# A change to a kernel

A Trainium2 kernel in Tile. Each change is traced through the code before it is run; then its result is given, and at the end why.

## The inputs

From the reference program:

~~~python
D_MODEL = 1024
BATCH = 1
SEQ = 1024
DEPTH = 2
GRID_W = 64
CTX_LEN = 256
HEAD_DIM = 64
ROPE_THETA = 10000.0
EPS = 1e-6
ATTN_SCALE = HEAD_DIM ** -0.5
Q_BLOCK = 128
ATT_WIDTH = D_MODEL // 2
ATT_HEADS = ATT_WIDTH // HEAD_DIM
ATT_KV_HEADS = ATT_HEADS // 4
ATT_GROUP = ATT_HEADS // ATT_KV_HEADS
ATT_KV_WIDTH = ATT_KV_HEADS * HEAD_DIM
POOL_WINDOWS = (2, 4, 8, 16)
POOL_WIDTH = D_MODEL // 4
POOL_GROUP_DIM = POOL_WIDTH // len(POOL_WINDOWS)
NA_WIDTH = D_MODEL // 4
NA_HEADS = NA_WIDTH // HEAD_DIM
NA_KH_MAX = 8
NA_KW = 16
MIX_WIDTH = ATT_WIDTH + POOL_WIDTH + NA_WIDTH
IN_SPLITS = (ATT_WIDTH, ATT_KV_WIDTH, ATT_KV_WIDTH, ATT_WIDTH,
             POOL_WIDTH, POOL_WIDTH,
             NA_WIDTH, NA_WIDTH, NA_WIDTH, NA_WIDTH)
IN_OFFSETS = tuple(int(o) for o in np.cumsum((0,) + IN_SPLITS))
IN_WIDTH = IN_OFFSETS[-1]
SPLIT_POINTS = IN_OFFSETS[1:-1]
kernel_name = "hybrid_parallel_heads_diffusion_block"
_drawn_inputs = setup_inputs
def setup_inputs(seed: int = 0) -> dict:
    key = jax.random.key(seed)
    ks = jax.random.split(key, 16)
    f32 = jnp.float32
    n = lambda k, shape: jax.random.normal(k, shape, f32)
    return {
        "x": n(ks[0], (BATCH, SEQ, D_MODEL)),
        "c": n(ks[1], (BATCH, D_MODEL)),
        "ctx": n(ks[2], (BATCH, CTX_LEN, D_MODEL)),
        "c_ctx": n(ks[3], (D_MODEL,)),
        "norm_gain": 1.0 + 0.02 * n(ks[4], (DEPTH, D_MODEL)),
        "w_mod": 0.5 * D_MODEL ** -0.5 * n(ks[5], (DEPTH, D_MODEL, 3 * D_MODEL)),
        "b_mod": 0.02 * n(ks[6], (DEPTH, 3 * D_MODEL)),
        "w_in": D_MODEL ** -0.5 * n(ks[7], (DEPTH, D_MODEL, IN_WIDTH)),
        "att_q_gain": 1.0 + 0.02 * n(ks[8], (DEPTH, HEAD_DIM)),
        "att_k_gain": 1.0 + 0.02 * n(ks[9], (DEPTH, HEAD_DIM)),
        "pool_w": POOL_GROUP_DIM ** -0.5 * n(ks[10], (DEPTH, len(POOL_WINDOWS), POOL_GROUP_DIM, POOL_GROUP_DIM)),
        "pool_scale": 1.0 + 0.02 * n(ks[11], (DEPTH, POOL_WIDTH)),
        "na_q_gain": 1.0 + 0.02 * n(ks[12], (DEPTH, HEAD_DIM)),
        "na_k_gain": 1.0 + 0.02 * n(ks[13], (DEPTH, HEAD_DIM)),
        "na_rpb": 0.1 * n(ks[14], (DEPTH, NA_HEADS, 2 * NA_KH_MAX - 1, 2 * NA_KW - 1)),
        "w_out": MIX_WIDTH ** -0.5 * n(ks[15], (DEPTH, MIX_WIDTH, D_MODEL)),
    }
def setup_inputs(seed=0):
    import zlib
    import numpy as np
    out = dict(_drawn_inputs(seed))
    spreads = {}
    factors = {'ctx': 5.203,
     'norm_gain': 8.0,
     'b_mod': 4.77,
     'att_q_gain': 8.0,
     'att_k_gain': 8.0,
     'pool_scale': 8.0,
     'na_q_gain': 8.0,
     'na_k_gain': 8.0,
     'na_rpb': 28.187}
    for name, (base, spread) in spreads.items():
        noise = np.random.default_rng([zlib.crc32(name.encode()), seed]).standard_normal(out[name].shape)
        drawn = base * np.exp(spread * noise) if base else spread * noise
        out[name] = __import__('jax').numpy.asarray(drawn.astype(out[name].dtype))
    for name, factor in factors.items():
        out[name] = (out[name] * factor).astype(out[name].dtype)
    return out
~~~

## The kernel

This version passes the check below. Parts that the changes do not touch are left out, as marked.

~~~python
from contextlib import ExitStack
import concourse.bass as bass
import concourse.tile as tile
from concourse import mybir
from concourse._compat import with_exitstack
F32 = mybir.dt.float32
F32R = mybir.dt.float32r
BF16 = mybir.dt.bfloat16
AF = mybir.ActivationFunctionType
ALU = mybir.AluOpType
AX = mybir.AxisListType
PSUM = bass.MemoryType.PSUM
DRAM = bass.MemoryType.DRAM
P = 128
D = 1024
SEQ = 1024
CTX = 256
NT = SEQ + CTX
DEPTH = 2
KT = D // P
NTL = SEQ // P
NTT = NT // P
HD = 64
EPS = 1e-6
NEG = -1e30
PB = 7
QB = 6
GA_AHEAD = 8
C_AQ, C_AK, C_AG, C_BZ, C_NQ, C_NV, C_NG = 0, 512, 768, 1280, 1792, 2304, 2560
POOL_W = (2, 4, 8, 16)
RPB_PAD = 64
RPB_H = 15 * 31
RPB_S = 2 * RPB_PAD + DEPTH * 4 * RPB_H
def na_keys(j):
    if j < 2:
        return 0, 4, 6 - 2 * j
    if j < 6:
        return j - 2, 5, None
    return 4, 4, 14 - 2 * j
class _Env:
    pass
class _Lag:
    def __init__(self):
        self.q = []
    def later(self, k, fn):
        self.q.append((k, fn))
    def tick(self):
        due = [fn for k, fn in self.q if k <= 0]
        self.q = [(k - 1, fn) for k, fn in self.q if k > 0]
        for fn in due:
            fn()
    def flush(self):
        while self.q:
            self.tick()
@with_exitstack
def hybrid_block_kernel(
    ctx: ExitStack,
    tc: tile.TileContext,
    x, c, ctx_in, c_ctx, norm_gain, w_mod, b_mod, w_in, att_q_gain, att_k_gain,
    pool_w, pool_scale, na_q_gain, na_k_gain, na_rpb, w_out,
    k_ident, k_cos, k_sin, k_mask, k_edge, k_sel,
    out,
):
    nc = tc.nc
    PE, ACT, DVE, POOL, SP = nc.tensor, nc.scalar, nc.vector, nc.gpsimd, nc.sync
    def pool(name, bufs=1, space=None, side=None):
        kw = {}
        if space is not None:
            kw["space"] = space
        if space is not DRAM:
            kw["reuse_waits"] = "tile"
        if side is not None:
            kw["side"] = side
        return tc.tile_pool(name=name, bufs=bufs, **kw)
    ACT.preload_act_table_set("natural_log_exp_and_others")
    ctx.enter_context(tc.manual_schedule(engines={mybir.EngineType.PE}))
    dram = ctx.enter_context(pool("dram", 1, DRAM))
    const = ctx.enter_context(pool("const"))
    small = ctx.enter_context(pool("small", 4))
    pss = ctx.enter_context(pool("pss", 1, PSUM))
    ps_b = [pss.tile([P, 512], F32, name=f"ps_b{i}") for i in range(3)]
    ps_c = pss.tile([P, 512], F32, name="ps_c")
    wide = _Env()
    wide.n, wide.b = 0, 0
    wide.px = ctx.enter_context(ExitStack())
    def use_banks(kind):
        wide.px.close()
        wp_ = wide.px.enter_context(pool(f"psw{wide.b}_{wide.n}", 1, PSUM))
        n, w = (4, 512) if kind == "one" else (2, 1024)
        wide.t = [wp_.tile([P, w], F32, name=f"ps_w{i}") for i in range(n)]
    def ps_wide(name):
        wide.n += 1
        return wide.t[wide.n % len(wide.t)]
    ps_pair = ps_bank = ps_wide
    def ps_one(name):
        wide.b += 1
        return ps_b[wide.b % 3]
    def ps_acc(name):
        return ps_c
    def dt_(shape, name, dt=F32):
        return dram.tile(shape, dt, name=name)
    modd = [dt_([2, 3 * D], f"modd{l}") for l in range(DEPTH)]
    rpbd = dt_([64, RPB_S], "rpbd")
    xs = dt_([NTT, P, D], "xs")
    qad = dt_([4, 2, P, NT], "qad")
    kad = dt_([1, 2, P, NT], "kad")
    qnd = dt_([2, 2, P, NT], "qnd")
    knd = dt_([2, 2, P, NT], "knd")
    agd = dt_([4, P, SEQ], "agd")
    agc = dt_([2, P, 512], "agc")
    ngd = dt_([NTT, P, 256], "ngd")
    upd = dt_([2, P, NT], "upd")
    ident = const.tile([P, P], F32, name="ident")
    SP.dma_start(out=ident, in_=k_ident)
    ones = const.tile([P, 64], F32, name="ones")
    DVE.memset(ones, 1.0)
    onec = const.tile([P, 1], F32, name="onec")
    DVE.memset(onec, 1.0)
    cmask = const.tile([P, 64], F32, name="cmask")
    SP.dma_start(out=cmask, in_=k_mask)
    edge = const.tile([P, 2, 16], F32, name="edge")
    gcol = const.tile([P, 4, DEPTH], F32, name="gcol")
    def load_gains():
        for i, g in enumerate((na_k_gain, att_k_gain, att_q_gain, na_q_gain)):
            for hf in range(2):
                SP.dma_start(out=gcol[hf * 64:(hf + 1) * 64, i, :], in_=g.rearrange("l d -> d l"))
        DVE.tensor_scalar(out=gcol[:, 2:4], in0=gcol[:, 2:4], scalar1=0.125, scalar2=None, op0=ALU.mult)
    hh = const.tile([P, KT, NT], F32R, name="hh")
    hl = const.tile([P, KT, NT], F32R, name="hl")
    cvec = const.tile([P, KT, 2], F32, name="cvec")
    acol = const.tile([P, DEPTH, 2, KT], F32, name="acol")
    bcol = const.tile([P, DEPTH, 2, KT], F32, name="bcol")
    nbcol = const.tile([P, DEPTH, 2, KT], F32, name="nbcol")
    def rsqrt(v, n, tag):
        t = small.tile([P, n], F32, tag=tag + "t", name="rs_t")
        y = small.tile([P, n], F32, tag=tag + "y", name="rs_y")
        a = small.tile([P, n], F32, tag=tag + "a", name="rs_a")
        ACT.activation(out=t, in_=v, func=AF.Ln)
        ACT.activation(out=y, in_=t, func=AF.Exp, scale=-0.5)
        DVE.tensor_tensor(out=a, in0=y, in1=y, op=ALU.mult)
        DVE.scalar_tensor_tensor(out=a, in0=a, scalar=-0.5, in1=v, op0=ALU.mult, op1=ALU.mult)
        DVE.scalar_tensor_tensor(out=y, in0=a, scalar=1.5, in1=y, op0=ALU.add, op1=ALU.mult)
        return y
    def sigmoid(dst, src):
        ACT.activation(out=dst, in_=src, func=AF.Exp, scale=-1.0)
        ACT.activation(out=dst, in_=dst, func=AF.Ln, bias=onec)
        ACT.activation(out=dst, in_=dst, func=AF.Exp, scale=-1.0)
    def mod_part(l, c0, wpool, wbufs):
        st = _Env()
        def step(k):
            if k == 0:
                st.b = wpool.tile([P, 256], F32, name="bmod")
# ... lines 153 to 156 left out
            t = wpool.tile([P, D], F32, name="wmod", bufs=wbufs)
# ... lines 158 to 161 left out
            if k == KT - 1:
                m = wpool.tile([P, 256], F32, name="msb")
                for n in range(4):
                    r = slice(32 * n, 32 * n + 2)
                    DVE.tensor_tensor(out=m[r], in0=st.ps[r, 0:256], in1=st.b[r], op=ALU.add)
                    SP.dma_start(out=modd[l][:, c0 + n * 256:c0 + (n + 1) * 256], in_=m[r])
        return [lambda k=k: step(k) for k in range(KT)]
    def mod_cols(l):
        g = small.tile([P, KT], F32, tag="gcol", name="gcol")
        SP.dma_start(out=g, in_=norm_gain[l].rearrange("(k p) -> p k", p=P))
        for v in range(2):
            SP.dma_start(out=bcol[:, l, v, :], in_=modd[l][v, 0:D].rearrange("(k p) -> p k", p=P))
            s = small.tile([P, KT], F32, tag="scol", name="scol")
            SP.dma_start(out=s, in_=modd[l][v, D:2 * D].rearrange("(k p) -> p k", p=P))
            DVE.scalar_tensor_tensor(out=acol[:, l, v, :], in0=s, scalar=1.0, in1=g, op0=ALU.add, op1=ALU.mult)
            DVE.tensor_scalar(out=nbcol[:, l, v, :], in0=bcol[:, l, v, :], scalar1=-1.0, scalar2=None, op0=ALU.mult)
    def rows3(t):
        return t.rearrange("p (k c) -> p k c", c=P)
    def h_norm(n, hp=None):
        ss = small.tile([P, 4], F32, tag="lnss", name="lnss")
        xts, outs = [], []
        def add(xt):
            o = rows3(hp.tile([P, D], F32, name="xn", bufs=4)) if hp else hl[:, :, NTL * P:(NTL + 1) * P]
            i = len(xts)
            xts.append(xt)
            outs.append(o if hp else xt)
            ACT.activation(out=o, in_=xt, func=AF.Square, accum_out=ss[:, i:i + 1])
        def done():
            vv = small.tile([P, 4], F32, tag="lnv", name="lnv")
            DVE.tensor_scalar(out=vv[:, :n], in0=ss[:, :n], scalar1=1.0 / D, scalar2=EPS, op0=ALU.mult, op1=ALU.add)
            y = rsqrt(vv[:, :n], n, "ln")
            for i, xt in enumerate(xts):
                DVE.tensor_scalar(out=outs[i], in0=xt, scalar1=y[:, i:i + 1], scalar2=None, op0=ALU.mult)
            return outs
        return add, done
    def h_norm_all(xts):
        add, done = h_norm(len(xts))
        for xt in xts:
            add(xt)
        return done()
    def h_steps(l, t0, xns, hp, tname="htmp"):
# ... lines 203 to 205 left out
        def step(k):
            ps = ps_one("ps_ht")
            for i in range(n):
                PE.transpose(ps[:, i * P:(i + 1) * P], xns[i][:, k, :], ident)
            a, b, nb = acol[:, l, v, k:k + 1], bcol[:, l, v, k:k + 1], nbcol[:, l, v, k:k + 1]
            dst = hh[:, k, t0 * P:t0 * P + w]
            ACT.activation(out=dst, in_=ps[:, :w], func=AF.Identity, scale=a, bias=b)
            tmp = hp.tile([P, 512], F32, name=tname, bufs=2)
            POOL.tensor_scalar(out=tmp[:, :w], in0=dst.bitcast(F32), scalar1=1.0, scalar2=nb, op0=ALU.mult, op1=ALU.add)
            DVE.scalar_tensor_tensor(out=hl[:, k, t0 * P:t0 * P + w], in0=ps[:, :w], scalar=a, in1=tmp[:, :w],
                                     op0=ALU.mult, op1=ALU.subtract)
        return [lambda k=k: step(k) for k in range(KT)]
    def x_rows(t):
        return x[0, t * P:(t + 1) * P, :] if t < NTL else ctx_in[0, (t - NTL) * P:(t - NTL + 1) * P, :]
    def split_w(pair, raw, cols):
        ACT.activation(out=pair[0][:, cols], in_=raw, func=AF.Copy)
        DVE.tensor_tensor(out=pair[1][:, cols], in0=raw, in1=pair[0][:, cols].bitcast(F32), op=ALU.subtract)
    CHUNKS = ((0, 4), (4, 4), (8, 2))
# ... lines 224 to 230 left out
    def load_x(t0, n, tiles):
        for i, xt in enumerate(tiles):
            SP.dma_start(out=xt, in_=rows3(x_rows(t0 + i)))
        return tiles
    x0 = load_x(0, 4, [rows3(pm.tile([P, D], F32, name="xt", bufs=8)) for _ in range(4)])
    vrow = pm.tile([40, P], F32, name="vrow")
# ... lines 237 to 239 left out
    sel = pm.tile([P, 2], F32, name="sel")
    SP.dma_start(out=sel, in_=k_sel)
    def mod_load(j):
        blk = stg.tile([P, KT, 256], F32, name="wmod", bufs=4)
        for i in range(2):
            SP.dma_start(out=blk[:, :, i * P:(i + 1) * P],
                         in_=w_mod[0, :, i * D + j * P:i * D + (j + 1) * P].rearrange("(k p) c -> p k c", p=P))
        return blk
    def mod_rows(blk):
        ps = ps_acc("ps_mod")
        for k in range(KT):
            g = k % 4 * 32
            PE.matmul(ps[g:g + 32, 0:256], csel[:, k, :], blk[:, k, :], start=(k < 4), stop=(k >= 4))
        m = pm.tile([P, 256], F32, name="mrows", bufs=2)
        ACT.activation(out=m, in_=ps[:, 0:256], func=AF.Copy)
        return m
    def mod_set(j, m):
        ps = ps_one("ps_sel")
        for i in range(2):
            PE.matmul(ps[:, 2 * i:2 * i + 2], m[:, i * P:(i + 1) * P], sel, start=True, stop=True)
        DVE.tensor_scalar(out=acol[:, 0, :, j], in0=ps[:, 2:4], scalar1=vcol[:, 32 + j:33 + j], scalar2=vcol[:, 16 + j:17 + j],
                          op0=ALU.add, op1=ALU.mult)
        DVE.tensor_scalar(out=bcol[:, 0, :, j], in0=ps[:, 0:2], scalar1=vcol[:, 24 + j:25 + j], scalar2=None, op0=ALU.add)
        DVE.tensor_scalar(out=nbcol[:, 0, :, j], in0=bcol[:, 0, :, j], scalar1=-1.0, scalar2=None, op0=ALU.mult)
    blocks = [mod_load(0)]
    ps = ps_one("ps_v")
    PE.transpose(ps[:, 0:40], vrow, ident[0:40, 0:40])
    vcol = pm.tile([P, 40], F32, name="vcol")
    DVE.tensor_copy(vcol, ps[:, 0:40])
    DVE.tensor_scalar(out=vcol[:, 32:40], in0=vcol[:, 32:40], scalar1=1.0, scalar2=None, op0=ALU.add)
    csig = pm.tile([P, 16], F32, name="csig")
# ... lines 271 to 273 left out
    csel = pm.tile([P, KT, 32], F32, name="csel")
# ... lines 275 to 277 left out
    def emit_bias(kz):
        z = kz.tile([64, RPB_PAD], F32, name="rpbz")
        DVE.memset(z, 0.0)
        SP.dma_start(out=rpbd[:, 0:RPB_PAD], in_=z)
        SP.dma_start(out=rpbd[:, RPB_S - RPB_PAD:], in_=z)
        SP.dma_start(out=rpbd[:, RPB_PAD:RPB_S - RPB_PAD],
                     in_=na_rpb.rearrange("l h a b -> (l h a b)").unsqueeze(0).to_broadcast([64, DEPTH * 4 * RPB_H]))
    def head(src, h, kind, cols):
        return src[h // 2, kind, h % 2 * 64:(h % 2 + 1) * 64, cols]
    def load_parts(t, src, h, cols, top=0):
        for kind in range(2):
            i = kind ^ top
            SP.dma_start(out=t[i * 64:(i + 1) * 64].bitcast(F32), in_=head(src, h, kind, cols))
    for l in range(DEPTH):
# ... lines 292 to 302 left out
        def fill(n=1):
            for _ in range(n):
                if todo:
                    todo.pop(0)()
        def load_w_tile(cols, k):
            wh = wp.tile([P, 512], F32R, name="wh", bufs=9)
            wl = wp.tile([P, 512], F32R, name="wl", bufs=9)
            raw = wp.tile([P, 512], F32, name="wraw", bufs=4)
            o = 0
            for c0, w in cols:
                SP.dma_start(out=raw[:, o:o + w], in_=w_in[l, k * P:(k + 1) * P, c0:c0 + w])
                o += w
            split_w((wh, wl), raw[:, :o], slice(0, o))
            return wh, wl
        def load_w(cols):
            return [load_w_tile(cols, k) for k in range(KT)]
        def proj_tok(W, t, n, off=0):
            ps = ps_bank("ps_tok")
            ts_ = slice(t * P, (t + 1) * P)
            for k in range(KT):
                wh, wl = W[k]
                a, b = hh[:, k, ts_], hl[:, k, ts_]
                PE.matmul(ps[:, :n], a, wh[:, off:off + n], start=(k == 0), stop=False)
                PE.matmul(ps[:, :n], a, wl[:, off:off + n], start=False, stop=False)
                PE.matmul(ps[:, :n], b, wh[:, off:off + n], start=False, stop=(k == KT - 1))
            return ps
        def feat_step(ps, W, k, f, t0, n):
            wh, wl = W[k]
            fs, ts_ = slice(f * P, (f + 1) * P), slice(t0, t0 + n)
            PE.matmul(ps[:, :n], wh[:, fs], hh[:, k, ts_], start=(k == 0), stop=False)
            PE.matmul(ps[:, :n], wh[:, fs], hl[:, k, ts_], start=False, stop=False)
            PE.matmul(ps[:, :n], wl[:, fs], hh[:, k, ts_], start=False, stop=(k == KT - 1))
        def proj_feat(W, f, t0, n, bank=None):
            ps = (bank or ps_bank)("ps_feat")
            for k in range(KT):
                feat_step(ps, W, k, f, t0, n)
            return ps
        def silu_to(dst, ps, n, s=None):
            s = s or wp.tile([P, 512], F32, name="sig", bufs=2)
            sigmoid(s[:, :n], ps)
            DVE.tensor_tensor(out=dst, in0=ps, in1=s[:, :n], op=ALU.mult)
        ntok = SEQ if last else NT
        L = ntok + (24 if last else 32)
        streams = [(0, 8, SEQ)] + ([] if last else [(SEQ, 24 + SEQ, CTX)])
        def pool_mix(f):
            z = zt[:, f]
            sa = pb.tile([P, NT + 32], F32, name="sa", tag="sa")
            sb = pb.tile([P, NT + 32], F32, name="sb", tag="sb")
            pl = pb.tile([P, NT], F32, name="pl")
# ... lines 352 to 366 left out
        def pool_out(f, pl):
            wbd = pb.tile([P, P], F32, name="wbd", bufs=2)
# ... lines 369 to 371 left out
            psc = pb.tile([P, 1], F32, name="psc", bufs=2)
            SP.dma_start(out=psc, in_=pool_scale[l, f * P:(f + 1) * P].unsqueeze(1))
            for t0, n in chunks:
                ps = ps_one("ps_pb")
                PE.matmul(ps[:, :n], wbd, pl[:, t0:t0 + n], start=True, stop=True)
                DVE.scalar_tensor_tensor(out=ub[:, f, t0:t0 + n], in0=ps[:, :n], scalar=psc, in1=ub[:, f, t0:t0 + n],
                                         op0=ALU.mult, op1=ALU.mult)
                SP.dma_start(out=upd[f, :, t0:t0 + n], in_=ub[:, f, t0:t0 + n])
        def pool_in(f, t0, n, ps):
            if f < 2:
                o = t0 + (8 if t0 < SEQ else 24)
                ACT.activation(out=zt[:, f, o:o + n], in_=ps[:, :n], func=AF.Copy)
            else:
                silu_to(ub[:, f - 2, t0:t0 + n], ps[:, :n], n)
        if l:
            W = early_w + [load_w_tile([(C_BZ, 512)], k) for k in range(2, KT)]
# ... lines 388 to 403 left out
        else:
            W = []
            banks = [ps_bank("ps_feat") for _ in range(4)]
            rows = None
            x1 = [rows3(pm.tile([P, D], F32, name="xt", bufs=8)) for _ in range(4)]
            for j in range(KT + 4):
# ... lines 410 to 425 left out
                if j == KT:
                    SP.dma_start(out=edge, in_=k_edge)
                    x2 = load_x(NTL, 2, [rows3(pm.tile([P, D], F32, name="xt", bufs=8)) for _ in range(2)])
# ... lines 429 to 439 left out
        if l:
            av = lp.tile([P, NTT, 128], F32, name="av")
        nv = lp.tile([P, NTT, 256], F32, name="nv")
        if not l:
            av = lp.tile([P, NTT, 128], F32, name="av")
# ... lines 445 to 447 left out
        zt = pb.tile([P, 2, NT + 32], F32, name="zt")
        ub = pb.tile([P, 2, NT], F32, name="ub")
        DVE.memset(zt[:, :, 0:8], 0.0)
        DVE.memset(zt[:, :, 8 + SEQ:24 + SEQ], 0.0)
        if not last:
            DVE.memset(zt[:, :, 24 + NT:32 + NT], 0.0)
        for f in range(2):
            pool_in(f, 0, 512, banks[f])
# ... lines 456 to 458 left out
        for t0, n in chunks[1:2]:
            for f in range(4):
                pool_in(f, t0, n, proj_feat(W, f, t0, n, ps_one if l or f == 3 else None))
                fill(3)
        for t0, n in chunks[2:]:
# ... lines 464 to 471 left out
        if l == 0:
# ... lines 473 to 475 left out
            for c0 in (0, D, 2 * D):
                todo += mod_part(1, c0, modp, 2)
            todo.append(lambda: mod_cols(1))
        pb = pbx.enter_context(pool(f"pc{l}", side=left))
        if l == 0:
            emit_bias(pb)
        pl = pool_mix(0)
        W = load_w([(C_NG, 256)])
        if l == 0:
            load_gains()
        for t in range(ntq):
            ps = proj_tok(W, t, 256)
            g = wp.tile([P, 512], F32, name="gate", bufs=2)
# ... lines 489 to 496 left out
        W = load_w([(C_AK, 256), (C_NV, 256)])
        ipx = ExitStack()
        def open_ip():
            env.ip = ipx.enter_context(pool(f"ip{l}", side=left))
            ip = env.ip
            cs, sn = [ip.tile([P, NTL, 64], F32, name=n) for n in ("cos", "sin")]
# ... lines 503 to 505 left out
            for nm, gain in (("k", att_k_gain), ("q", att_q_gain)):
                g = ip.tile([P, 64], F32, name="g" + nm)
# ... lines 508 to 510 left out
                ct = ip.tile([P, NTL, 64], F32, name="ct" + nm)
                st = ip.tile([P, NTL, 64], F32, name="st" + nm)
# ... lines 513 to 522 left out
        def qk_norm(ps, nh, t, rope):
            ip = env.ip
            w = nh * 64
            sq = ip.tile([P, 512], F32, name="sq", bufs=2)
            ACT.activation(out=sq[:, :w], in_=ps, func=AF.Square)
            ss = small.tile([P, 8], F32, tag="qss", name="qss")
            DVE.reduce_sum(out=ss[:, :nh], in_=sq[:, :w].rearrange("p (h d) -> p h d", d=64), axis=AX.X)
            v = small.tile([P, 8], F32, tag="qv", name="qv")
            DVE.tensor_scalar(out=v[:, :nh], in0=ss[:, :nh], scalar1=1.0 / HD, scalar2=EPS, op0=ALU.mult, op1=ALU.add)
            y = rsqrt(v[:, :nh], nh, "qk")
            xn = ip.tile([P, 512], F32, name="qkn", bufs=3)
# ... lines 534 to 539 left out
            r = ip.tile([P, 512], F32, name="qkr", bufs=3)
            r2 = ip.tile([P, 512], F32, name="qkr2", bufs=1)
# ... lines 542 to 553 left out
        def qk_store(xr, np_, t, gain, dst):
            ps = ps_one("ps_qk").rearrange("p (a b) -> p a b", a=4)
            for i in range(np_):
                PE.transpose(ps[:, i, :], xr[:, i * P:(i + 1) * P], ident)
            hi = env.ip.tile([P, 4, P], F32R, name="qkhi", bufs=3)
            lo = env.ip.tile([P, 4, P], F32R, name="qklo", bufs=3)
# ... lines 560 to 570 left out
        for t in list(range(NTL, NTT)) + list(range(NTL)):
# ... lines 572 to 576 left out
            fill()
            lag.later(2, lambda xr=xr, t=t, lat=lat: qk_store(xr, 1, t, None if lat else env.gc["ak"], kad))
            lag.tick()
        W = load_w([(C_AQ, 512)])
        for t in range(ntq):
# ... lines 582 to 584 left out
            fill()
            lag.later(2, lambda xr=xr, t=t, lat=lat: qk_store(xr, 4, t, None if lat else env.gc["aq"], qad))
            lag.tick()
        W = load_w([(C_NQ, 512)])
        for t in range(NTT):
            if t < ntq:
                ps = proj_tok(W, t, 512)
                xr = qk_norm(ps, 8, t, None)
                lag.later(2, lambda xr=xr, t=t: qk_store(xr, 2, t, env.gc["nq"], qnd))
                lag.later(2, lambda xr=xr, t=t: qk_store(xr[:, 256:512], 2, t, env.gc["nk"], knd))
                fill()
            else:
                ps = proj_tok(W, t, 256, 256)
                xr = qk_norm(ps[:, 0:256], 4, t, None)
                lag.later(2, lambda xr=xr, t=t: qk_store(xr, 2, t, env.gc["nk"], knd))
            lag.tick()
        W = load_w([(C_AG, 512)])
        gates = []
        def gate_tok(t):
            ps = proj_tok(W, t, 512)
            g = wp.tile([P, 512], F32, name="gate", bufs=2)
            silu_to(g, ps, 512)
            SP.dma_start(out=agc[t - NTL], in_=g)
        def gate_out(ps, f, t0, n, s=None):
            g = s or wp.tile([P, 512], F32, name="gate", bufs=2)
            silu_to(g, ps, 512, s)
            SP.dma_start(out=agd[f, :, t0:t0 + n], in_=g)
        def gate_feat(f, t0, n):
            gate_out(proj_feat(W, f, t0, n, ps_one if f == 3 else None), f, t0, n)
        gates = [lambda t=t: gate_tok(t) for t in range(NTL, ntq)]
        gates += [lambda f=f, t0=t0, n=n: gate_feat(f, t0, n) for f in range(4) for t0, n in chunks[:2]]
        for g in gates[:2]:
            g()
# ... lines 618 to 622 left out
        akx, attx = ExitStack(), ExitStack()
        ak_ = akx.enter_context(pool(f"attk{l}", side=left))
        tab_bufs = [(ak_.tile([P, 14, 64], F32, name=f"ntab{i}"), ak_.tile([P, 10, 64], F32, name=f"itab{i}")) for i in range(2)]
        def kst():
            return ak_.tile([P, NT], F32R, name="kst", bufs=6)
        def load_high(src, h):
            k1 = kst()
            for i in range(2):
                SP.dma_start(out=k1[i * 64:(i + 1) * 64].bitcast(F32), in_=head(src, h, 1, slice(0, NT)))
            return k1
        def load_gk(g):
            k1, k2 = load_high(kad, g), kst()
            SP.dma_start(out=k2[64:128].bitcast(F32), in_=head(kad, g, 0, slice(0, NT)))
            POOL.memset(k2[0:64].bitcast(F32), 0.0)
            POOL.memset(k2[0:1].bitcast(F32), 1.0)
            return k1, k2
        def na_table(h):
            T, I = tab_bufs[h % 2]
            for qr in range(2):
                off = RPB_PAD + (l * 4 + h) * RPB_H + (1 - qr) * 31 + 15
                SP.dma_start(out=T[qr * 64:(qr + 1) * 64],
                             in_=bass.AP(rpbd.tensor, rpbd.offset + off, [[RPB_S - 1, 64], [31, 14], [1, 64]]))
            DVE.tensor_tensor(out=T, in0=T, in1=cmask.unsqueeze(1).to_broadcast([P, 14, 64]), op=ALU.add)
        def na_inner(h):
            T, I = tab_bufs[h % 2]
            ACT.activation(out=I, in_=T[:, 2:12], func=AF.Copy)
            POOL.memset(I[0:64, 8:10], NEG)
            POOL.memset(I[64:128, 0:1], NEG)
            POOL.memset(I[64:128, 9:10], NEG)
        def load_nq(h, c0, n):
            t = ak_.tile([P, 512], F32R, name="nq", tag="q", bufs=QB)
            load_parts(t[:, :n], qnd, h, slice(c0, c0 + n), 1 - h % 2)
            return t
        cur = {}
        def na_keys_load(pr):
            heads = (2 * pr, 2 * pr + 1)
            k1 = [load_high(knd, h) for h in heads]
            k2 = kst()
            SP.dma_start(out=k2.bitcast(F32), in_=knd[pr, 0])
            cur["k", pr] = [(k1[hi], k2[hi * 64:(hi + 1) * 64]) for hi in range(2)]
        def na_q(pr, cc):
            cur["q", pr, cc] = [load_nq(2 * pr + hi, cc * 512, 512 if cc < 2 else 256) for hi in range(2)]
# ... lines 665 to 670 left out
        def store_u(f, t0, n, u, eng=DVE):
            dst = hh[:, f, t0:t0 + n]
            ACT.activation(out=dst, in_=u, func=AF.Copy)
            eng.tensor_tensor(out=hl[:, f, t0:t0 + n], in0=u, in1=dst.bitcast(F32), op=ALU.subtract)
        def pool_u(f, t0, n):
            u = ap_.tile([P, 512], F32, name="fin", tag="fin", bufs=4)
            SP.dma_start(out=u[:, :n], in_=upd[f, :, t0:t0 + n])
            store_u(4 + f, t0, n, u[:, :n])
        def pair_unit(t, f, qs, ks, kbase, vs, k0, nk, tabs, gsrc):
# ... lines 680 to 685 left out
            def scores(hi):
                q1, q2 = qs(hi)
                k1, k2 = ks[hi]
                S = ps_pair("ps_s")
                segs = [(base, k0 * P, 512 - base), (512, k0 * P + 512 - base, 256)] if nk else []
                segs.append((768, SEQ, 256))
                for o, kc, n in segs:
                    kc -= kbase
                    PE.matmul(S[:, o:o + n], q1, k1[:, kc:kc + n], start=True, stop=False)
                    PE.matmul(S[:, o:o + n], q2, k2[:, kc:kc + n], start=False, stop=True)
                m = small.tile([P, 1], F32, tag="m2", name="m2")
                DVE.reduce_max(out=m, in_=S[:, 768:1024], axis=AX.X)
                if nk:
                    m1 = small.tile([P, 1], F32, tag="m1", name="m1")
                    DVE.tensor_tensor_reduce(out=S[:, base:768], in0=S[:, base:768], in1=tabs[hi], scale=1.0, scalar=m,
                                             op0=ALU.add, op1=ALU.max, accum_out=m1)
                    m = m1
                nm = small.tile([P, 1], F32, tag="nm", name="nm")
                DVE.tensor_scalar(out=nm, in0=m, scalar1=-1.0, scalar2=None, op0=ALU.mult)
                st.s[hi] = S, nm
            def weights(hi):
                if hi == 0:
                    st.gate = ap_.tile([P, P], F32, name="ngate", bufs=3)
                    SP.dma_start(out=st.gate, in_=gsrc)
                    st.rg = ap_.tile([P, P], F32, name="rg", bufs=3)
                S, nm = st.s[hi]
                p = ap_.tile([P, 1024], F32, name="prob", tag="prob", bufs=PB)
                sm = small.tile([P, 1], F32, tag="sm", name="sm")
                ACT.activation(out=p[:, base:1024], in_=S[:, base:1024], func=AF.Exp, bias=nm, accum_out=sm)
                r = small.tile([P, 1], F32, tag="rr", name="rr")
# ... lines 716 to 719 left out
            def transposes(hi):
                p = st.p[hi]
                blocks = [p[:, base + i * P:base + (i + 1) * P] for i in range(nt)] + ([st.rg] if hi else [])
                pt = ap_.tile([P, 1024], F32, name="probt", tag="prob", bufs=PB)
                for i0 in range(0, len(blocks), 4):
                    part = blocks[i0:i0 + 4]
                    T = ps_one("ps_t")
                    for i, b in enumerate(part):
                        PE.transpose(T[:, i * P:(i + 1) * P], b, ident)
                    o = pt[:, i0 * P:(i0 + len(part)) * P]
                    ACT.activation(out=o, in_=T[:, :len(part) * P], func=AF.Copy)
                st.pt[hi] = pt
            def values():
                o_ps = ps_acc("ps_o")
                for i, kt in enumerate(tiles):
                    for hi in range(2):
                        PE.matmul(o_ps[hi * 64:(hi + 1) * 64, 0:P], vs(hi, kt), st.pt[hi][:, i * P:(i + 1) * P],
                                  start=(i == 0), stop=(i == nt - 1))
                u = ap_.tile([P, P], F32, name="una", bufs=2)
                DVE.tensor_tensor(out=u, in0=o_ps[:, 0:P], in1=st.pt[1][:, nt * P:(nt + 1) * P], op=ALU.mult)
                store_u(f, t * P, P, u, POOL)
            return scores, weights, transposes, values
        units, before = [], {}
        for h in range(2):
            before[3 + h] = [lambda h=h: na_inner(h)]
        def early(i, fn):
            before.setdefault(max(i, 0), []).append(fn)
        order = [0, 1, 6, 7, 4, 5, 2, 3] + list(range(NTL, ntq))
        for pr in range(2):
            s0 = len(units)
            units += [("n", pr, t) for t in order]
            early(s0, lambda pr=pr: na_q(pr, 1))
            if not last:
                early(s0 + 4, lambda pr=pr: na_q(pr, 2))
            if pr == 0:
                early(s0 + 2, lambda: na_keys_load(1))
                for h in range(2):
                    early(s0 + 5 + h, lambda h=h: na_table(2 + h))
                early(len(units) - 1, lambda: na_q(1, 0))
                for h in range(2):
                    early(len(units) + 1 + h, lambda h=h: na_inner(2 + h))
            else:
                early(s0 + 4, lambda: gk(0))
        if not last:
            for g in range(2):
                for pr in range(2):
                    early(len(units) - 2, lambda f=2 * g + pr: ctx_q(f))
                    units += [("c", 2 * g + pr, t) for t in range(NTL, NTT)]
        early(len(units) - 4, lambda: gk(1))
        for i, (f, (t0, n)) in enumerate([(f, c) for f in range(2) for c in chunks]):
            early(2 + 2 * i, lambda f=f, t0=t0, n=n: pool_u(f, t0, n))
        def ctx_q(f):
            cur["cq", f] = []
            for hi in range(2):
                t2 = ap_.tile([P, 2, CTX], F32R, name="cq", tag="fin", bufs=4)
                load_parts(t2[:, 0], qad, 2 * f + hi, slice(SEQ, NT))
                POOL.memset(t2[0:64, 1].bitcast(F32), 0.0)
                SP.dma_start(out=t2[64:128, 1].bitcast(F32), in_=head(qad, 2 * f + hi, 1, slice(SEQ, NT)))
                cur["cq", f].append(t2)
        def make_unit(kind, pr, t):
            if kind == "n":
                cc = t // 4
                qt = cur["q", pr, cc]
                ts_ = slice((t - 4 * cc) * P, (t - 4 * cc + 1) * P)
                if t < NTL:
                    k0, nk, tr = na_keys(t)
                    tabs = [[b.rearrange("p a k -> p (a k)") for b in tb] for tb in tab_bufs]
                    tb = [tabs[hi][1] if tr is None else tabs[hi][0][:, tr * 64:tr * 64 + nk * P] for hi in range(2)]
                else:
                    k0, nk, tb = 0, 0, None
                return pair_unit(t, 6 + pr, lambda hi: (qt[hi][:, ts_], qt[hi][hi * 64:(hi + 1) * 64, ts_]), cur["k", pr], 0,
                                 lambda hi, kt: nv[:, kt, (2 * pr + hi) * 64:(2 * pr + hi + 1) * 64], k0, nk, tb,
                                 ngd[t, :, pr * P:(pr + 1) * P])
            f, g = pr, pr // 2
            cq = cur["cq", f]
            ts_ = slice((t - NTL) * P, (t - NTL + 1) * P)
            return pair_unit(t, f, lambda hi: (cq[hi][:, 0, ts_], cq[hi][:, 1, ts_]), [gk(g)] * 2, 0,
                             lambda hi, kt: av[:, kt, g * 64:(g + 1) * 64], 0, 0, None,
                             agc[t - NTL, :, f * P:(f + 1) * P])
        gks = {}
        def gk(g):
            if g not in gks:
                gks[g] = load_gk(g)
            return gks[g]
        def ga_unit(cc, g, pr):
            f = 2 * g + pr
            cs = slice(cc * 512, (cc + 1) * 512)
            st = _Env()
            st.q1, st.q2 = (hh[:, f, cs], hl[:, f, cs]), [None] * 2
            st.p, st.acc = {}, [None] * 2
            def load():
                for hi in range(2):
                    load_parts(st.q1[hi], qad, 2 * f + hi, cs)
            def load2():
                for hi in range(2):
                    st.q2[hi] = ak_.tile([P, 512], F32R, name="gq", tag="q", bufs=QB)
                    load_parts(st.q2[hi], qad, 2 * f + hi, cs)
            def shift(i):
                hi, j = divmod(i, 10)
                if i == 0:
                    load2()
                    st.mx = small.tile([P, 2, 4, 3], F32, tag="gmx", name="gmx")
                q1, mx = st.q1[hi], st.mx[:, hi]
                k1 = gk(g)[0]
                S = ps_one("ps_m")
                if j < 8:
                    qt, half = divmod(j, 2)
                    PE.matmul(S, q1[:, qt * P:(qt + 1) * P], k1[:, half * 512:(half + 1) * 512], start=True, stop=True)
                    DVE.reduce_max(out=mx[:, qt, half:half + 1], in_=S, axis=AX.X)
                    return
                q0 = 2 * (j - 8)
                for i in range(2):
                    PE.matmul(S[:, i * 256:(i + 1) * 256], q1[:, (q0 + i) * P:(q0 + i + 1) * P], k1[:, SEQ:NT], start=True, stop=True)
                DVE.reduce_max(out=mx[:, q0:q0 + 2, 2], in_=S.rearrange("p (a b) -> p a b", a=2), axis=AX.X)
                if hi and j == 9:
                    st.nn = small.tile([P, 8], F32, tag="gnn", name="gnn")
                    DVE.tensor_reduce(out=st.nn, in_=st.mx.rearrange("p h q k -> p (h q) k"), op=ALU.max, axis=AX.X, negate=True)
            def shift_rows():
                T = ps_one("ps_mt")
                PE.transpose(T[0:8, 0:P], st.nn, ident)
                r = ak_.tile([8, P], F32R, name="gmr", bufs=2)
                ACT.activation(out=r, in_=T[0:8, 0:P], func=AF.Copy)
                for hi in range(2):
                    SP.dma_start(out=st.q2[hi][0:1, :].rearrange("o (i p) -> o i p", p=P).bitcast(F32),
                                 in_=r[4 * hi:4 * hi + 4, :].bitcast(F32))
            def scores(hi, kp):
                k1, k2 = gk(g)
                S = ps_pair("ps_st").rearrange("p (a b) -> p a b", a=2)
                for i in range(2):
                    kc = slice((2 * kp + i) * P, (2 * kp + i + 1) * P)
                    PE.matmul(S[:, i, :], k1[:, kc], st.q1[hi], start=True, stop=False)
                    PE.matmul(S[:, i, :], k2[:, kc], st.q2[hi], start=False, stop=True)
                p = ap_.tile([P, 2, 512], F32, name="gp", tag="prob", bufs=PB)
                ACT.activation(out=p, in_=S, func=AF.Exp)
                st.p[hi, kp] = p
                pf = p.rearrange("p a b -> p (a b)")
                if kp == 1:
                    st.acc[hi] = ap_.tile([P, 1024], F32, name="gacc", tag="prob", bufs=PB)
                    POOL.tensor_tensor(out=st.acc[hi], in0=st.p[hi, 0].rearrange("p a b -> p (a b)"), in1=pf, op=ALU.add)
                elif kp > 1:
                    eng = DVE if kp == 4 else POOL
                    eng.tensor_tensor(out=st.acc[hi], in0=st.acc[hi], in1=pf, op=ALU.add)
                if kp == 4:
                    DVE.tensor_tensor(out=st.acc[hi][:, 0:512], in0=st.acc[hi][:, 0:512], in1=st.acc[hi][:, 512:1024], op=ALU.add)
            def values(kp, i):
                if kp == 0 and i == 0:
                    st.o = ps_acc("ps_go")
                kt = 2 * kp + i
                for hi in range(2):
                    PE.matmul(st.o[hi * 64:(hi + 1) * 64, :], av[:, kt, g * 64:(g + 1) * 64], st.p[hi, kp][:, i, :],
                              start=(kt == 0), stop=(kt == NTT - 1))
                if kt == NTT - 1:
                    st.osb = ap_.tile([P, 512], F32, name="gosb", tag="fin", bufs=4)
                    ACT.activation(out=st.osb, in_=st.o, func=AF.Copy)
            def finish():
                s_ps = ps_one("ps_gs")
                for hi in range(2):
                    PE.matmul(s_ps[hi * 64:(hi + 1) * 64, :], ones, st.acc[hi][:, 0:512], start=True, stop=True)
                gt = ap_.tile([P, 512], F32, name="ggate", tag="fin", bufs=4)
                SP.dma_start(out=gt, in_=agd[f, :, cs])
                r0 = ap_.tile([P, 512], F32, name="gr0", tag="fin", bufs=4)
                ACT.activation(out=r0, in_=s_ps, func=AF.Ln)
                ACT.activation(out=r0, in_=r0, func=AF.Exp, scale=-1.0)
                t1 = ap_.tile([P, 512], F32, name="gt1", tag="fin", bufs=4)
                DVE.tensor_tensor(out=t1, in0=s_ps, in1=r0, op=ALU.mult)
                DVE.scalar_tensor_tensor(out=t1, in0=t1, scalar=-2.0, in1=r0, op0=ALU.add, op1=ALU.mult)
                POOL.tensor_tensor(out=gt, in0=gt, in1=st.osb, op=ALU.mult)
                DVE.scalar_tensor_tensor(out=t1, in0=t1, scalar=-1.0, in1=gt, op0=ALU.mult, op1=ALU.mult)
                store_u(f, cc * 512, 512, t1)
            return shift, scores, values, finish, load, shift_rows
        gunits = [ga_unit(cc, g, pr) for cc in range(2) for g in range(2) for pr in range(2)]
        shifts = []
        for i, u in enumerate(gunits):
            own = [lambda u=u, j=j: u[0](j) for j in range(20)]
            shifts += own[:2] + ([gunits[i - 1][5]] if i else []) + own[2:]
        shifts.append(gunits[-1][5])
        for i in range(2):
            early(len(units) - 12, gunits[i][4])
        use_banks("pair")
        first = make_unit(*units[0])
        for hi in range(2):
            first[0](hi)
        last_gate = 3, 512, 512
        ps_gate = proj_feat(W, *last_gate, ps_acc)
        wst.close()
        prex = ExitStack()
        pre = prex.enter_context(pool(f"pre{l}", side=right))
        ap_ = attx.enter_context(pool(f"attp{l}", side=right))
        prev = [None, None]
        nun = len(units)
        n_shifts = 7 if last else 10
        n_ahead = 21 + GA_AHEAD
        def shift_step(n, least=0):
            for _ in range(n):
                if len(shifts) > least:
                    shifts.pop(0)()
        n_all = len(shifts)
        for n, u in enumerate(units + [None, None]):
            for fn in before.get(n, ()):
                fn()
            fns = (make_unit(*u) if n else first) if u else None
            p1, p2 = prev
            for hi in range(2):
                if fns and n:
                    fns[0](hi)
                if p1:
                    p1[2](hi)
                if fns:
                    fns[1](hi)
                if hi == 0 and n >= nun - n_shifts:
                    shift_step(1, n_all - n_ahead)
            shift_step(2 if n >= nun - n_shifts else 0, n_all - n_ahead)
            if n == 1:
                gate_out(ps_gate, *last_gate, tab_bufs[0][1].rearrange("p a k -> p (a k)")[:, 0:512])
            if p2:
                p2[3]()
            prev = [fns, p1]
        shift_step(n_ahead - (n_all - len(shifts)))
        wo = [(pre.tile([P, D], F32R, name="woh0"), pre.tile([P, D], F32R, name="wol0"))]
        for i in range(2):
            raw = pre.tile([P, 512], F32, name="woraw")
            SP.dma_start(out=raw, in_=w_out[l, 0:P, i * 512:(i + 1) * 512])
            split_w(wo[0], raw, slice(i * 512, (i + 1) * 512))
        nu = len(gunits)
        for i in range(nu):
            _, scores, values, finish, _, _ = gunits[i]
            pv = gunits[i - 1] if i else None
            if i + 2 < nu:
                gunits[i + 2][4]()
            for kp in range(5):
                lagv = None
                if kp:
                    lagv = lambda h, kp=kp: values(kp - 1, h)
                elif pv:
                    lagv = lambda h: pv[2](4, h)
                scores(0, kp)
                shift_step(1)
                if lagv:
                    lagv(0)
                    lagv(1)
                shift_step(2 if kp == 4 else 1)
                scores(1, kp)
                shift_step(2)
                if kp == 2 and pv:
                    pv[3]()
        gunits[-1][2](4, 0)
        gunits[-1][2](4, 1)
        akx.close()
        lay.close()
        opx, oprx = ExitStack(), ExitStack()
        op = opx.enter_context(pool(f"op{l}", side=left))
        def wo_tiles(k):
            return op.tile([P, D], F32R, name=f"woh{k}"), op.tile([P, D], F32R, name=f"wol{k}")
        if l:
            wo += [wo_tiles(k) for k in range(1, KT)]
            raws = [op.tile([P, D], F32, name=f"woraw{i}") for i in range(3)][::-1]
        else:
            raws = [op.tile([P, D], F32, name=f"woraw{i}") for i in range(2)]
            w7 = wo_tiles(KT - 1)
            wo += [wo_tiles(k) for k in range(1, KT - 1)] + [w7]
            raws.append(op.tile([P, D], F32, name="woraw2"))
        def load_wo(k):
            raw = raws[(k - 1) % 3]
            SP.dma_start(out=raw, in_=w_out[l, k * P:(k + 1) * P, :])
            split_w(wo[k], raw, slice(0, D))
        for k in range(1, 3):
            load_wo(k)
        gunits[-1][3]()
        attx.close()
        opr = oprx.enter_context(pool(f"opr{l}", side=right))
        for k in range(3, KT):
            load_wo(k)
        gb = opr.tile([P, D], F32, name="gateb")
        y = opr.tile([P, D], F32, name="yg")
        def proj_out(t):
            ps = ps_pair("ps_y").rearrange("p (a b) -> p a b", a=2)
            ts_ = slice(t * P, (t + 1) * P)
            def step(k):
                oh, ol = wo[k]
                a, b = hh[:, k, ts_], hl[:, k, ts_]
                for i2 in range(2):
                    cs = slice(i2 * 512, (i2 + 1) * 512)
                    PE.matmul(ps[:, i2, :], a, oh[:, cs], start=(k == 0), stop=False)
                    PE.matmul(ps[:, i2, :], a, ol[:, cs], start=False, stop=False)
                for i2 in range(2):
                    PE.matmul(ps[:, i2, :], b, oh[:, i2 * 512:(i2 + 1) * 512], start=False, stop=(k == KT - 1))
            return ps.rearrange("p a b -> p (a b)"), step
        ochunks = CHUNKS[:2] if last else (CHUNKS[2],) + CHUNKS[:2]
        todo = []
        pair = None
        for t0, n in ochunks:
            if t0 != 4:
                SP.dma_start(out=gb, in_=modd[l][0 if t0 < NTL else 1, 2 * D:3 * D].unsqueeze(0).to_broadcast([P, D]))
            if not last:
                add, done = h_norm(n, opr)
            for i in range(n):
                t = t0 + i
                ts_ = slice(t * P, (t + 1) * P)
                xt = opr.tile([P, D], F32, name="xr", bufs=4)
                SP.dma_start(out=xt, in_=x_rows(t) if l == 0 else xs[t])
                if pair is None:
                    pair = [proj_out(t + i2) for i2 in range(2)]
                    for k in range(KT):
                        for _, f in pair:
                            f(k)
                    ps = pair.pop(0)[0]
                elif pair:
                    ps = pair.pop(0)[0]
                elif last and t == NTL - 1:
                    for c0, w in ((0, 512), (512, 256), (768, 256)):
                        ps, cs = ps_one("ps_y"), slice(c0, c0 + w)
                        for k in range(KT):
                            a, b = hh[:, k, ts_], hl[:, k, ts_]
                            PE.matmul(ps[:, :w], a, wo[k][0][:, cs], start=(k == 0), stop=False)
                            PE.matmul(ps[:, :w], a, wo[k][1][:, cs], start=False, stop=False)
                            PE.matmul(ps[:, :w], b, wo[k][0][:, cs], start=False, stop=(k == KT - 1))
                        DVE.tensor_tensor(out=y[:, cs], in0=ps[:, :w], in1=gb[:, cs], op=ALU.mult)
                        DVE.tensor_tensor(out=xt[:, cs], in0=xt[:, cs], in1=y[:, cs], op=ALU.add)
                        SP.dma_start(out=out[0, ts_, cs], in_=xt[:, cs])
                    continue
                else:
                    ps, f = proj_out(t)
                    for k in range(KT):
                        f(k)
                        if todo and k in ((5, 6, 7) if i == 0 else (0, 2, 4, 6)):
                            todo.pop(0)()
                        if not last and t == NTL - 1 and k == 3:
                            early_w = []
                            for j in range(2):
                                w2 = pre.tile([P, D], F32R, name=("woh0", "wol0")[j])
                                w2 = w2[:, 0:512], w2[:, 512:1024]
                                raw = pre.tile([P, 512], F32, name="woraw")
                                SP.dma_start(out=raw, in_=w_in[l + 1, j * P:(j + 1) * P, C_BZ:C_BZ + 512])
                                split_w(w2, raw, slice(0, 512))
                                early_w.append(w2)
                DVE.tensor_tensor(out=y, in0=ps, in1=gb, op=ALU.mult)
                DVE.tensor_tensor(out=xt, in0=xt, in1=y, op=ALU.add)
                if last:
                    SP.dma_start(out=out[0, ts_, :], in_=xt)
                    continue
                if t < NTL:
                    SP.dma_start(out=xs[t], in_=xt)
                add(rows3(xt))
            if not last:
# ... lines 1064 to 1067 left out
def _constants():
# ... lines 1069 to 1074 left out
    for a, pos in enumerate((t // 64, t % 64)):
        ang = pos.astype(np.float32)[:, None] * inv[None, :]
        for hf in range(2):
            cos[:, a, hf] = np.cos(ang)
            sin[:, a, hf] = np.sin(ang) * np.float32(-1.0 if hf == 0 else 1.0)
    tok = lambda m: np.ascontiguousarray(m.reshape(NTL, P, 64).transpose(1, 0, 2))
    col = np.arange(64)
    c0 = np.clip(col - 8, 0, 48)
    okc = (col[None, :] >= c0[:, None]) & (col[None, :] < c0[:, None] + 16)
    mask = np.tile(np.where(okc, 0.0, NEG).astype(np.float32), (2, 1))
# ... lines 1085 to 1093 left out
_INS = ['x', 'c', 'ctx', 'c_ctx', 'norm_gain', 'w_mod', 'b_mod', 'w_in', 'att_q_gain', 'att_k_gain',
        'pool_w', 'pool_scale', 'na_q_gain', 'na_k_gain', 'na_rpb', 'w_out']
_OUTS = [((1, 1024, 1024), 'float32')]
def kernel(**inputs):
# ... lines 1098 to 1104 left out
    for name in _INS:
        a = _np.ascontiguousarray(inputs[name])
        arrays[f"in_{name}_dram"] = a
        args.append(nc.dram_tensor(f"in_{name}_dram", a.shape, _mybir.dt.from_np(a.dtype), kind="ExternalInput").ap())
    for name, a in _constants().items():
        arrays[f"in_{name}_dram"] = a
        args.append(nc.dram_tensor(f"in_{name}_dram", a.shape, _mybir.dt.from_np(a.dtype), kind="ExternalInput").ap())
    for i, (shape, dtype) in enumerate(_OUTS):
        dt = _mybir.dt.from_np(_np.dtype(dtype))
        args.append(nc.dram_tensor(f"out_{i}_dram", shape, dt, kind="ExternalOutput").ap())
# ... lines 1115 to 1120 left out
~~~

## The check

Each version is built for the chip and then run in the instruction-level simulator with its race detector on. The run must end, and the outputs must be finite and agree with the reference within bounds. A version can fail by a data race, a semaphore race, a deadlock, NaN or inf, wrong values, a read of memory that it has not written, or a refusal by the build. The simulator fills memory that was never written with NaN and refuses most reads of bytes that still belong to an earlier tile. Tile gives a tile its slot at its first write; tiles of one tag take their slots in the order in which the code first writes them, while other ready work may be reordered; a deadlock over slots is found when the kernel is built.

## Change 1, to the kernel above

~~~diff
--- before.py
+++ after.py
@@ -26,6 +26,7 @@
 PB = 7
 QB = 6
 GA_AHEAD = 8
+GA_SHIFTS = ((1, 0, 2), (2, 1, 2), (1, 1, 2), (3, 0, 3), (1, 1, 1))
 C_AQ, C_AK, C_AG, C_BZ, C_NQ, C_NV, C_NG = 0, 512, 768, 1280, 1792, 2304, 2560
 POOL_W = (2, 4, 8, 16)
 RPB_PAD = 64
@@ -854,7 +855,7 @@
                 st.p[hi, kp] = p
                 pf = p.rearrange("p a b -> p (a b)")
                 if kp == 1:
-                    st.acc[hi] = ap_.tile([P, 1024], F32, name="gacc", tag="prob", bufs=PB)
+                    st.acc[hi] = ak_.tile([P, NT], F32, name="gacc", tag="kst", bufs=6)[:, 0:1024]
                     POOL.tensor_tensor(out=st.acc[hi], in0=st.p[hi, 0].rearrange("p a b -> p (a b)"), in1=pf, op=ALU.add)
                 elif kp > 1:
                     eng = DVE if kp == 4 else POOL
@@ -871,10 +872,12 @@
                 if kt == NTT - 1:
                     st.osb = ap_.tile([P, 512], F32, name="gosb", tag="fin", bufs=4)
                     ACT.activation(out=st.osb, in_=st.o, func=AF.Copy)
+            def sums():
+                st.s = ps_one("ps_gs")
+                for hi in range(2):
+                    PE.matmul(st.s[hi * 64:(hi + 1) * 64, :], ones, st.acc[hi][:, 0:512], start=True, stop=True)
             def finish():
-                s_ps = ps_one("ps_gs")
-                for hi in range(2):
-                    PE.matmul(s_ps[hi * 64:(hi + 1) * 64, :], ones, st.acc[hi][:, 0:512], start=True, stop=True)
+                s_ps = st.s
                 gt = ap_.tile([P, 512], F32, name="ggate", tag="fin", bufs=4)
                 SP.dma_start(out=gt, in_=agd[f, :, cs])
                 r0 = ap_.tile([P, 512], F32, name="gr0", tag="fin", bufs=4)
@@ -886,7 +889,7 @@
                 POOL.tensor_tensor(out=gt, in0=gt, in1=st.osb, op=ALU.mult)
                 DVE.scalar_tensor_tensor(out=t1, in0=t1, scalar=-1.0, in1=gt, op0=ALU.mult, op1=ALU.mult)
                 store_u(f, cc * 512, 512, t1)
-            return shift, scores, values, finish, load, shift_rows
+            return shift, scores, values, finish, load, shift_rows, sums
         gunits = [ga_unit(cc, g, pr) for cc in range(2) for g in range(2) for pr in range(2)]
         shifts = []
         for i, u in enumerate(gunits):
@@ -942,28 +945,28 @@
             split_w(wo[0], raw, slice(i * 512, (i + 1) * 512))
         nu = len(gunits)
         for i in range(nu):
-            _, scores, values, finish, _, _ = gunits[i]
+            _, scores, values, finish, _, _, _ = gunits[i]
             pv = gunits[i - 1] if i else None
             if i + 2 < nu:
                 gunits[i + 2][4]()
             for kp in range(5):
-                lagv = None
-                if kp:
-                    lagv = lambda h, kp=kp: values(kp - 1, h)
-                elif pv:
-                    lagv = lambda h: pv[2](4, h)
+                n0, n1, n2 = GA_SHIFTS[kp]
                 scores(0, kp)
-                shift_step(1)
-                if lagv:
-                    lagv(0)
-                    lagv(1)
-                shift_step(2 if kp == 4 else 1)
+                shift_step(n0)
+                if kp == 1 and pv:
+                    pv[2](4, 0)
+                    pv[2](4, 1)
+                    pv[6]()
+                elif kp in (2, 4):
+                    for j in range(4):
+                        values(kp - 2 + j // 2, j % 2)
+                shift_step(n1)
                 scores(1, kp)
-                shift_step(2)
-                if kp == 2 and pv:
+                shift_step(n2)
+                if kp == 1 and pv:
                     pv[3]()
-        gunits[-1][2](4, 0)
-        gunits[-1][2](4, 1)
+        for f in (lambda: gunits[-1][2](4, 0), lambda: gunits[-1][2](4, 1), gunits[-1][6]):
+            f()
         akx.close()
         lay.close()
         opx, oprx = ExitStack(), ExitStack()
~~~

### Trace

1. The diff, in order.
 - Hunk 1 adds `GA_SHIFTS`, five triples indexed by `kp`.
 - Hunk 2 moves `gacc` from tag "prob" of `ap_` (PB = 7) to tag "kst" of `ak_` (6 slots of `[P, NT]`), sliced to 1024 columns.
 - Hunk 3 splits `finish`: the new `sums` takes a bank with `ps_one` and runs the two `ones` matmuls; `finish` reads `st.s`.
 - Hunk 4 returns `sums` as item 6.
 - Hunk 5 rewrites the unit loop: shift pacing from the table, values of two `kp` at once at kp 2 and 4, the previous unit's last values, `sums` and `finish` at kp 1, and a tail of values, values, sums.

2. Hunk 1, pacing. The sums are 3, 5, 4, 6 and 3, which is 21 per unit. `shifts` holds 20 entries for unit 0 and 21 for each later unit, plus a final row step: 20 + 147 + 1 = 168. Exactly `n_ahead` = 29 are consumed before the loop. `shift_rows` of unit m sits at index 22 + 21m, and at the start of unit m indices below 29 + 21m are done. The rows of unit m are therefore issued before its `scores`. The pacing holds.

3. Hunk 2, slots. `kst()` names its tile "kst" and gives no tag, so the default tag is taken to be that name, as the loop tiles elsewhere rely on. First writes: three tiles for each of two neighbourhood pairs (six), then two each for `gk(0)` and `gk(1)`. The four `gk` tiles live until the last unit, which leaves two slots for `gacc`, one per `hi`. Does unit i+1 hang while it waits for them? The write at `scores(0, 1)` is a POOL add. It waits for the `sums` matmuls of unit i, which PE issues later, after `scores(0, 1)`, two shifts and `values(4, ...)`. Those PE matmuls need S, freed by ACT exps; the exps need "prob" slots, not the POOL add itself. `sums` of unit i needs only earlier POOL adds and DVE adds of unit i. No cycle arises.

4. "prob" slots. Just before `values` 0 and 1 run, live tiles are (0,0), (1,0), (0,1), (1,1), (0,2): five. Before `values` 2 and 3: (0,2), (1,2), (0,3), (1,3), (0,4): five. Before the late `values(4, ...)`: (0,4), (1,4) and three of the next unit: five. Seven suffice, with two fewer users than before.

5. Operand types. `gacc` is F32 and feeds an F32 matmul against `ones`; POOL and DVE touch it in SBUF only. Its last access is the tail's `gunits[-1][6]`, before `akx.close()`. The last `finish` after the close reads `st.s`, `st.osb` and `ap_` tiles, none in `ak_`. That closes the lifetime.

6. Hunk 5, the accumulator `ps_c`. `values(4, 1)` of the previous unit copies `st.o` to `osb` at kp 1, and the new unit's `values(0, 0)` comes at kp 2, so the copy is recorded first and the overwrite waits for it. Within a unit kt runs 0 to 9 in order, with start at kt 0 and stop at kt 9. Closed.

7. Hunk 3, the bank of `sums`. `ps_one` does not make a new tile: `wide.b += 1` and `return ps_b[wide.b % 3]`. There are three fixed tiles, so a fourth call returns the first one's bank, and only dependencies in recorded order protect it. Is `st.s` still intact when `finish` reads it? In the old code the matmuls and the reads stood together in `finish`. Now, at kp 1 with `n0, n1, n2` = 2, 1, 2, the recorded order is `scores(0, 1)`, two shifts, `values(4, 0)`, `values(4, 1)`, `pv[6]()`, `shift_step(1)`, `scores(1, 1)`, `shift_step(2)`, `pv[3]()`.

8. Count of calls between. `scores` uses `ps_pair`, which counts `wide.n`. `values` uses `ps_acc`. Each shift entry calls `ps_one` once: `S = ps_one("ps_m")` or `T = ps_one("ps_mt")`. If `sums` gets counter b, the three shifts get b+1, b+2 and b+3, and (b+3) % 3 = b % 3. The third shift writes the bank of `st.s` before `finish` is recorded.

9. Which entry is that, for i = 1? Consumed before `sums`: 29 + 21 + 3 + 2 = 55. The three are indices 55, 56, 57. Unit 2's entries start at 41: own 0 and own 1 at 41 and 42, the row step at 43, own 2 at 44, so index 57 is own 15. `divmod(15, 10)` gives hi = 1, j = 5, which takes the branch `PE.matmul(S, q1[...], k1[...], start=True, stop=True)` over the full `[P, 512]` bank. The pace equals the period of 21, so the same entry hits for i = 1 to 6; the last index there is 162, below 168. At i = 7 the list is exhausted.

10. What orders it? PE is under manual schedule and keeps program order; the Trainium skill's tensor engine page says matmuls start and complete in program order. The shift's matmul lands after the `sums` matmuls, and with `first_mm` it overwrites them. The reads in `finish` are recorded after it and wait for it. No race or foreign tile is involved: the accesses are ordered and the tile is the same, only the content is wrong.

11. Consequence. `finish` does `ACT.activation(out=r0, in_=s_ps, func=AF.Ln)` on raw attention scores instead of positive sums of exponentials. With q and k normalised over 64 dims, q's gain near 8 × 0.125 and k's near 8, scores have a spread of tens and both signs. Ln of a negative score is NaN in ordinary arithmetic; the skill gives no value for Ln below zero. `r0` then carries NaN through `t1` into `hh` and `hl` and the output projection. Were Ln to give something finite, the denominators would still be unrelated to the softmax sums.

12. Remaining places. The tail calls `sums` with no shifts left, and the last `finish` follows `load_wo`, which uses no `ps_one`, so that unit is right. The "fin" tag holds `osb`, `ggate`, `gr0`, `gt1`, four slots, as before.

13. Weighing. The slot and lifetime changes close. The overwritten sums bank is certain on every schedule, for six of eight units in each layer. The first visible sign is expected to be NaN from Ln of a negative score in layer 0, with finite wrong values as the second possibility.

Verdict before the run: it produces NaN or inf (chance of passing: 3 in 100).

### Result

The version produced NaN or inf.

~~~text
NonfiniteError: dt.float32@ps_b0_69_set:[[512, 128], [1, 512]]_acted has 32608 nan elements, 49.755859375%
~~~

## Trying a fix

Steps 8 to 10 found it: the third shift after `sums` refills `st.s` with raw scores. `ps_b0` is such a bank; its 32608 NaN of 128 × 512 elements, 49.755859375%, fit step 11's Ln of scores of both signs. At most two shifts may intervene.

~~~diff
--- before.py
+++ after.py
@@ -27,5 +27,5 @@
 QB = 6
 GA_AHEAD = 8
-GA_SHIFTS = ((1, 0, 2), (2, 1, 2), (1, 1, 2), (3, 0, 3), (1, 1, 1))
+GA_SHIFTS = ((1, 0, 2), (3, 1, 1), (1, 1, 2), (3, 0, 3), (1, 1, 1))
 C_AQ, C_AK, C_AG, C_BZ, C_NQ, C_NV, C_NG = 0, 512, 768, 1280, 1792, 2304, 2560
 POOL_W = (2, 4, 8, 16)
~~~

After `sums` takes counter b, the two shifts take b+1 and b+2, the other two banks. `finish` is then recorded before b+3 comes round, so that overwrite waits for its reads. The `kp` 1 total stays 5 and the unit total 21, so row steps and `gq` loads keep their places. A fault hidden behind the NaN, perhaps around the `gacc` slots, is the remaining risk; the built slot order makes it small. Chance of passing: 93 in 100.

The patched version passed the check.

The run bears out that two shifts between `sums` and `finish` leave the sums intact, and that the new `gacc` slots work in the simulator; the patched version was not run on a chip. The patch cures. It gives up a little of the chosen pacing: at `kp` 1 one shift moves ahead of the previous unit's last values. The sums of the last two units needed no mending.

## Why change 1 failed

The rule comes from the code: `return ps_b[wide.b % 3]` hands out three fixed tiles in turn, so a bank's content is good only until the write that follows the third later call, unless its reader is recorded before that write. Before the change the sums matmuls and their readers stood together in `finish`, with no call between. A chip would be harmed too: by the Trainium skill's PSUM page a `first_mm` matmul overwrites the elements that it writes, here the whole `[P, 512]` bank.

The trace in hindsight. Steps 7 to 10 decided it, and the recount agrees: index 57 for i = 1, 162 for i = 6, six of eight units overwritten.

Step 2 is false for the last unit: "`shift_rows` of unit m sits at index 22 + 21m" gives 169 for m = 7, but that entry is index 167; the pacing still holds.

Step 3 is false in "The four `gk` tiles live until the last unit": the `gk(0)` pair is last used by unit 5, since units 6 and 7 have g = 1, so its two slots then come free for `gacc` too. It also assumed the default tag of `kst()`.

Step 11 left open what Ln gives below zero; the result settles that for the simulator. The patched version keeps the new `gacc` slots and the 21 shifts per unit, with the `kp` 1 triple changed, and its pass bears out the conclusions of steps 2 to 4: no hang and no late row step.

To carry over. When a result's producer is split from its reader and the tile comes from a rotating list of fixed tiles, count every call to that rotation recorded between the two; with as many calls as there are tiles, a write to the tile handed out again overwrites the result with no race reported.
